# A change to a kernel

A Trainium2 kernel in raw Bass. Each change is traced through the code before it is run; then its result is given, and at the end why.

## The inputs

From the reference program:

~~~python
D_MODEL = 1024
BATCH = 1
SEQ = 256
DEPTH = 2
N_BRANCH = 4
BRANCH_WIDTH = 256
Q_BLOCK = 128
EPS = 1e-6
NEG_BIG = -1e30
DSA_HEADS = 4
DSA_HEAD_DIM = 64
DSA_Q_LATENT = 128
DSA_KV_LATENT = 128
IDX_HEADS = 8
IDX_DIM = 32
TOPK_MAX = 256
RWKV_HEADS = 4
RWKV_HEAD_DIM = 64
RWKV_LORA_W = 64
RWKV_LORA_A = 64
RWKV_LORA_G = 128
RWKV_GN_EPS = 64e-5
MLSTM_HEADS = 4
MLSTM_QK_DIM = 32
MLSTM_V_DIM = 64
MLSTM_CHUNK = 64
CONV_WIDTH = 4
GATE_SOFTCAP = 15.0
FOX_HEADS = 4
FOX_HEAD_DIM = 64
D_FF_DENSE = 2816
N_EXPERTS = 8
TOP_K_EXPERTS = 2
D_FF_EXPERT = 3584
N_DENSE_LAYERS = (DEPTH + 1) // 2
N_MOE_LAYERS = DEPTH // 2
DSA_SPLITS = (DSA_Q_LATENT, DSA_KV_LATENT, IDX_DIM, IDX_HEADS)
RWKV_WIDTH = RWKV_HEADS * RWKV_HEAD_DIM
RWKV_SPLITS = (RWKV_WIDTH, RWKV_WIDTH, RWKV_WIDTH, RWKV_LORA_W, RWKV_LORA_A, RWKV_LORA_G)
FOX_SPLITS = (FOX_HEADS * FOX_HEAD_DIM,) * 3 + (FOX_HEADS,)
GATE_SPLITS = (D_MODEL,) * N_BRANCH
D_IN = sum(GROUP_SPLITS)
~~~

The reference program's inputs, by name, type and shape:

~~~text
x: float32 [1, 256, 1024]
norm_mix_g: float32 [2, 1024]
w_in: float32 [2, 1024, 6964]
dsa_g_cq: float32 [2, 128]
dsa_g_ckv: float32 [2, 128]
dsa_g_kidx: float32 [2, 32]
dsa_w_uq: float32 [2, 128, 4, 128]
dsa_w_qidx: float32 [2, 128, 8, 32]
dsa_w_uv: float32 [2, 4, 128, 64]
rwkv_mu: float32 [2, 1024]
rwkv_w0: float32 [2, 256]
rwkv_w_up: float32 [2, 64, 256]
rwkv_a0: float32 [2, 256]
rwkv_a_up: float32 [2, 64, 256]
rwkv_g_up: float32 [2, 128, 256]
rwkv_k_k: float32 [2, 256]
rwkv_k_a: float32 [2, 256]
rwkv_r_k: float32 [2, 4, 64]
rwkv_ln_g: float32 [2, 256]
rwkv_ln_b: float32 [2, 256]
mlstm_conv_w: float32 [2, 4, 256]
mlstm_conv_b: float32 [2, 256]
mlstm_b_i: float32 [2, 4]
mlstm_b_f: float32 [2, 4]
mlstm_norm_g: float32 [2, 256]
fox_b_f: float32 [2, 4]
w_branch: float32 [2, 4, 256, 1024]
w_out: float32 [2, 1024, 1024]
norm_ffn_g: float32 [2, 1024]
ffn_w1: float32 [1, 1024, 2816]
ffn_w3: float32 [1, 1024, 2816]
ffn_w2: float32 [1, 2816, 1024]
moe_router: float32 [1, 1024, 8]
moe_w1: float32 [1, 8, 1024, 3584]
moe_w3: float32 [1, 8, 1024, 3584]
moe_w2: float32 [1, 8, 3584, 1024]
final_norm_g: float32 [1024]
~~~

## The kernel

This version passes the check below. Parts that the changes do not touch are left out, as marked.

~~~python
import numpy as np
import concourse.bass as bass
import concourse.mybir as mybir
F32 = mybir.dt.float32
F32R = mybir.dt.float32r
ALU = mybir.AluOpType
ACT = mybir.ActivationFunctionType
AX = mybir.AxisListType
P = 128
D = 1024
T = 256
TT = T // P
KC = D // P
LAYERS = 2
FF_DENSE = 2816
FF_EXPERT = 3584
EXPERTS = 8
# ... lines 18 to 34 left out
for _b, _n in enumerate(BRANCH_ORDER):
# ... lines 36 to 92 left out
EP_IN_BANK = [[n for n, b in EPISODES if b == k] for k in range(8)]
EP_NO = {n: EP_IN_BANK[b].index(n) for n, b in EPISODES}
# ... lines 95 to 99 left out
EXP_GROUPS = FF_EXPERT // 512
EXP_BLOCKS = FF_EXPERT // P
EXP_PIECES = 4 * EXP_GROUPS + EXP_BLOCKS // 2
# ... lines 103 to 109 stand in the diff
PLACE_RANK = [0, 4, 1, 5, 2, 6, 3, 7]
WIDE = [True, False, True, False, True, False, True, False]
HOLD = 96
THIRDS = HOLD // 32
PLACE_HOLDS = [HOLD if wide else P // 2 for wide in WIDE]
PLACE_MOST = [min(T, 2 * T // max(r, 1)) for r in PLACE_RANK]
OVER_PLACE = list(range(EXPERTS)) + [p for p in range(EXPERTS) if PLACE_MOST[p] > PLACE_HOLDS[p] + HOLD]
# ... lines 117 to 122 stand in the diff
    if n < PIECES:
        return EXPERT_SLOTS[(n - FIRST_EXPERT) % RING_EXPERT]
    return EXPERT_SLOTS[(n - PIECES) % RING_OVER]
RING_USES = []
for _n in range(PIECES + EXP_PIECES):
    RING_USES.append(1 + sum(ring_slot(_m) == ring_slot(_n) for _m in range(_n)))
SPLIT_GROUPS = [s for s in SCHEDULE if s in GROUPS or s.startswith("out")]
FIRST_OF = {}
# ... lines 131 to 150 left out
    at, out = 0, {}
# ... lines 152 to 158 left out
SMALL, N_SMALL = _columns([("w_uq", 512), ("w_qidx", 256), ("w_uv", 256), ("wa_up", 256), ("g_up", 256), ("router", 64),
# ... lines 160 to 166 left out
        at, n = CONST[name]
# ... lines 168 to 193 left out
def build(nc, x_in, stream, small_in, row_in, const_in, final_in, out):
    sems = {}
    def sem(name):
        if name not in sems:
            sems[name] = nc.alloc_semaphore(name)
        return sems[name]
    def sb(name, shape):
        return nc.alloc_sbuf_tensor(name, shape, F32)
    x = sb("resid", [P, TT, D])
    xn = sb("xn", [P, TT, D])
    small = sb("smalls", [P, N_SMALL])
# ... lines 205 to 207 left out
    place_i = nc.alloc_sbuf_tensor("place_i", [P, EXPERTS + OVERS], mybir.dt.int32)
    slab_at = -(-nc.sbuf_base // 32) * 32
    SLAB = (nc.sbuf_top - slab_at) // 32 * 8
    nc.alloc_sbuf_tensor("slab", [P, SLAB], F32)
    placed = [0]
    def place(name, shape, dtype):
        n = int(np.prod(shape[1:]))
        t = nc.alloc_sbuf_tensor_at(name, shape, dtype, offset=slab_at + 4 * placed[0])
        placed[0] += -(-n // 8) * 8
        assert placed[0] <= SLAB, (name, placed[0], SLAB)
        return t
    def both(name, shape):
        at = placed[0]
        plain = place(name, shape, F32)
        placed[0] = at
# ... lines 223 to 231 left out
    ARENA = SLAB - arena_at
    arena, arena_r = both("arena", [P, ARENA])
    placed[0] = placed_hT
    hT = place("hT", [P, KC, T], F32)
    placed[0] = arena_at
    high_dense = place("high_dense", [P, HIGH_DENSE - HIGH_MIX, PIECE], F32R)
    denseT_h = place("denseT_h", [P, DENSE_BLOCKS, T], F32R)
    denseT_l = place("denseT_l", [P, DENSE_BLOCKS, T], F32R)
    dsil = place("dsil", [P, 4, T], F32)
# ... lines 241 to 248 stand in the diff
    experts_at = placed[0] - arena_at
    def raw(n):
        i = ring_slot(n)
        if i < RING:
            return ring_a[:, i, :]
        return ring_b[:, i - RING, :] if i < RING + HIGH_MIX else ring_c[:, i - RING - HIGH_MIX, :]
# ... lines 255 to 259 left out
    def piece_in(n):
        return sem(f"piece{ring_slot(n)}_in")
    pb = [nc.alloc_psum_tensor(f"bank{i}", [P, 512], F32) for i in range(8)]
    ROUNDED = ("negtri", "pick", "ident")
    def c_(name):
        at, n = CONST[name]
        return const_r[:, at:at + n].bitcast(F32) if name in ROUNDED else const[:, at:at + n]
    def exact(name):
        at, n = CONST[name]
        return const_r[:, at:at + n]
    def s_(l, name):
        at, n = SMALL[name]
        return small[:, at:at + n]
    def r_(l, name):
        at, n = ROW[name]
        return row[:, at:at + n]
    top = [0]
    def area(*shape):
        n = int(np.prod(shape))
        a = arena[:, top[0]:top[0] + n]
        top[0] += n
        assert top[0] <= ARENA, top[0]
        if len(shape) == 2:
            a = a.rearrange("p (a b) -> p a b", a=shape[0])
        if len(shape) == 3:
            a = a.rearrange("p (a b c) -> p a b c", a=shape[0], b=shape[1])
        if len(shape) == 4:
            a = a.rearrange("p (a b c d) -> p a b c d", a=shape[0], b=shape[1], c=shape[2])
        return a
# ... lines 289 to 321 left out
    top[0] = shared
# ... lines 323 to 343 left out
    Ys, Yc, Yq = Wf, t0, cml
    rwkv_top = top[0]
    top[0] = max(attn_top, rwkv_top)
# ... lines 347 to 355 stand in the diff
    rtmp = area(TT, 64)
    over = area(8)
    of_expert = area(8, EXPERTS)
    of_place = area(8, EXPERTS + OVERS + 1)
    sits = area(EXPERTS, EXPERTS)
# ... lines 361 to 368 stand in the diff
        return pb[EP_BANK[name]]
    def full(eng, l, name):
        b = EP_BANK[name]
        eng.wait_ge(sem(f"bank{b}_full"), l * len(EP_IN_BANK[b]) + EP_NO[name] + 1)
    def drained(eng, l, name):
        b = EP_BANK[name]
        eng.wait_ge(sem(f"bank{b}_free"), l * len(EP_IN_BANK[b]) + EP_NO[name] + 1)
    def freed(name):
        return sem(f"bank{EP_BANK[name]}_free")
    def begin(eng, l, name):
        b = EP_BANK[name]
        before = l * len(EP_IN_BANK[b]) + EP_NO[name]
        if before:
            eng.wait_ge(sem(f"bank{b}_free"), before)
# ... lines 383 to 386 left out
    def tsl(tt):
        return slice(tt * P, tt * P + P)
# ... lines 389 to 391 left out
    def _(sp):
        sp.dma_start(x[:, :, :], x_in.rearrange("b (t p) d -> p (b t) d", p=P)).then_inc(sem("x_in"), 16)
        sp.dma_start(const[:, :], const_in).then_inc(sem("const_in"), 16)
        def load(n, before, i=None, step=0):
            src = stream[n] if i is None else stream[bass.ds(i * step + n, 1)].rearrange("a p n -> (a p) n")
            if before is not None:
                sp.wait_ge(sem("piece_used"), before + 1 if i is None else i * step + (before + 1))
            sp.dma_start(raw(n), src).then_inc(piece_in(n), 16)
        load(0, None)
        sp.dma_start(small[:, :], small_in[0]).then_inc(sem("small0_in"), 16)
        load(1, None)
        sp.dma_start(row[:, :], row_in[0:1, :].broadcast_to([P, N_ROW])).then_inc(sem("row0_in"), 16)
# ... lines 404 to 406 left out
        with sp.Fori(0, rounds) as i:
            for s in range(RING):
                load(RING + s, s, i, RING)
        for n in range(RING * (rounds + 1), FIRST_EXPERT):
            load(n, n - RING)
# ... lines 412 to 434 stand in the diff
                for j in range(EXP_PIECES):
                    load_placed(expert, j, PIECES + j, PIECES + j - RING_OVER, e)
        for tt in range(TT):
            sp.wait_ge(sem("out_ready"), tt + 1)
            sp.dma_start(out.rearrange("b (t p) d -> p (b t) d", p=P)[:, tt, :], xn[:, tt, :]).then_inc(sem("out_stored"), 16)
        sp.wait_ge(sem("out_stored"), 16 * TT)
    @block.tensor
    def _(pe):
        mm = nc.tensor.matmul
        pend = [0]
        ident = c_("ident")
        def smm(o, lhsT, rhs, start, stop):
            ins = mm(o, lhsT, rhs, start=start, stop=stop)
            if pend[0]:
                ins.then_inc(sem("piece_used"), pend[0])
                pend[0] = 0
            return ins
        def arrived(n, e=None):
            uses = 16 * RING_USES[n]
            pe.wait_ge(piece_in(n), uses if e is None else e * (16 * EXP_PIECES // RING_OVER) + uses)
# ... lines 455 to 463 left out
        def hparts(k, cols=slice(0, T)):
            return hT_h[:, k, cols], hT_l[:, k, cols]
        def fm_part(o, n0, kk, at, width, first=True, last=True):
            is_split(n0 + kk)
            for k in range(4):
                _, ins = parts(o, wparts(n0 + kk, k, 512, slice(at, at + width)), hparts(4 * kk + k),
                               first and kk == 0 and k == 0, last and kk == 1 and k == 3)
            return ins
        def tm_part(o, n0, kk, tt, at=0, width=512, first=True, last=True):
            is_split(n0 + kk)
            for k in range(4):
                _, ins = parts(o, hparts(4 * kk + k, tsl(tt)), wparts(n0 + kk, k, 512, slice(at, at + width)),
# ... lines 476 to 478 left out
        def quarter(l, step):
            q = quarters.get((l, step), 0)
            quarters[l, step] = q + 1
            n0 = FIRST_OF[l, step]
# ... lines 483 to 500 left out
                ins.then_inc(sem("piece_used"), 1)
# ... lines 502 to 705 left out
            def turn(ep, src):
                begin(pe, l, ep)
                for tt in range(TT):
                    for blk in range(2):
                        ins = nc.tensor.transpose(bank(ep)[:, tt * 256 + blk * P:tt * 256 + blk * P + P], src(blk, tt), ident)
                ins.then_inc(filled(ep), 1)
# ... lines 712 to 914 left out
        def dense():
            drained(pe, 0, "norm_ffn1")
            for g in range(DENSE_GROUPS):
                base = 0 if g % 2 else 4
                blocks = range(4 * g, min(4 * g + 4, DENSE_BLOCKS))
                for w in range(2):
                    n0 = FIRST_DENSE + 4 * g + 2 * w
                    for b in blocks:
                        if w == 0 and b >= 8:
                            pe.wait_ge(sem("dense_mul"), b - 7)
                        for k in range(KC):
# ... lines 926 to 930 left out
                            first, last = parts(pb[base + b % 4][:, w * T:w * T + T], wparts(n0 + k // 4, k % 4, 512, slice(c, c + P)),
                                                (hT_h[:, k, :], hT_l[:, k, :]), k == 0, k == KC - 1)
                            if b == blocks[-1] and k == 4:
                                first.then_inc(sem("piece_used"), 1)
# ... lines 935 to 937 left out
            for c in range(DENSE_BLOCKS // 2):
# ... lines 939 to 943 left out
                for tt in range(TT):
                    for k in range(2):
                        b = 2 * c + k
                        for half in range(2):
                            _, last = parts(pb[4 + 2 * tt + half][:, :], (denseT_h[:, b, tsl(tt)], denseT_l[:, b, tsl(tt)]),
# ... lines 949 to 958 left out
        def route():
# ... lines 960 to 967 left out
            mm(pb[5][:, 0:E1], c_("before"), took[:, 0, :], start=True, stop=True)
            mm(pb[5][:, E1:2 * E1], c_("ones")[:, 0:P], took[:, 0, :], start=True, stop=False)
# ... lines 970 to 998 stand in the diff
                    for q in range(4):
                        ins = smm(pb[bank0 + r // 2][32 * q:32 * q + 32, 256 * (r % 2):256 * (r % 2) + 256],
# ... lines 1001 to 1094 stand in the diff
        done = [0]
        def link(ins):
            done[0] += 1
            ins.then_inc(sem("act_chain"), 1)
            act_e.wait_ge(sem("act_chain"), done[0])
        def split_hi(n, used=None):
            act_e.wait_ge(piece_in(n), 16 * RING_USES[n])
            if used is not None:
                act_e.wait_ge(sem("piece_used"), used + 1)
            a(high(n), raw(n), ACT.Copy).then_inc(sem("split_hi"), 1)
# ... lines 1105 to 1299 left out
        for l in range(LAYERS):
            for s in SCHEDULE:
                following = next_split(l, s) if s in SPLIT_GROUPS else None
# ... lines 1303 to 1311 left out
            if l == 0:
# ... lines 1313 to 1318 left out
                def dense_high(g):
                    for b in range(4 * g, min(4 * g + 4, DENSE_BLOCKS)):
                        act_e.wait_ge(sem("dense_mul"), b + 1)
                        a(denseT_h[:, b, :], dsil[:, b % 4, :], ACT.Copy).then_inc(sem("dense_high"), 1)
# ... lines 1323 to 1329 left out
                        dense_high(g - 1)
        act_e.wait_ge(sem("top2_gap"), 1)
        a(rtmp[:, :, 34:35], rtmp[:, :, 33:34], ACT.Exp).then_inc(sem("top2_exp"), 1)
# ... lines 1333 to 1352 stand in the diff
                for q in range(2, 4):
# ... lines 1354 to 1384 stand in the diff
            link(a(hT_flat[tt], x[:, tt, :], ACT.Square, accum_out=stat[:, tt:tt + 1]))
            a(stat[:, 2 + tt:3 + tt], stat[:, tt:tt + 1], ACT.Sqrt, bias=c_("eps"), scale=1.0 / D).then_inc(sem("norm_std"), 1)
    @block.vector
    def _(ve):
        v = nc.vector
        done = [0]
        def link(ins):
            done[0] += 1
            ins.then_inc(sem("vec_chain"), 1)
            ve.wait_ge(sem("vec_chain"), done[0])
        def tt_(o, i0, i1, op):
            return v.tensor_tensor(o, i0, i1, op)
        def ts(o, i0, s1, op0, s2=None, op1=ALU.bypass):
            return v.tensor_scalar(o, i0, s1, s2, op0, op1)
# ... lines 1399 to 1430 left out
        def row_max(l, eps, max_sem, nmax):
            for i, ep in enumerate(eps):
                tt = i // 2
                full(ve, l, ep)
                first = 2 * (i % 2) if ep[0] == "d" else i % 2
# ... lines 1436 to 1815 left out
        for tt in range(TT):
# ... lines 1817 to 1827 left out
        for tt in range(TT):
# ... lines 1829 to 1836 left out
        for tt in range(TT):
            ins = tt_(rtmp[:, tt, 0:8], took[:, tt, 0:8], rtmp[:, tt, 56:64], ALU.subtract)
        link(ins)
        for tt in range(TT):
            ins = ts(weight[:, tt, 0:8], rtmp[:, tt, 0:8], rtmp[:, tt, 37:38], ALU.mult)
        link(ins)
        for tt in range(TT):
            ins = stt(weight[:, tt, 0:8], rtmp[:, tt, 56:64], rtmp[:, tt, 36:37], weight[:, tt, 0:8], ALU.mult, ALU.add)
        link(ins)
        ve.wait_ge(sem("ranks"), 1)
        link(v.tensor_copy(rank[:, :, :], pb[5][:, 0:2 * E1].rearrange("p (t e) -> p t e", t=TT)))
        def places():
# ... lines 1849 to 1852 left out
            v.tensor_copy(of_expert[:, 6, :], c_("iota")[:, 0:EXPERTS])
# ... lines 1854 to 1863 left out
            v.tensor_copy(place_i[:, 0:EXPERTS], of_place[:, 6, 0:EXPERTS]).then_inc(sem("placed"), 1)
# ... lines 1865 to 1868 left out
        g_ffn = s_(1, "g_ffn")
        def overs():
            link(v.tensor_copy(of_place[:, :, EXPERTS:2 * EXPERTS], of_place[:, :, 0:EXPERTS]))
            for i in range(EXPERTS, OVERS):
                at = EXPERTS + i
                ins = v.tensor_copy(of_place[:, :, at:at + 1], of_place[:, :, OVER_PLACE[i]:OVER_PLACE[i] + 1])
            if OVERS > EXPERTS:
                link(ins)
# ... lines 1877 to 1911 stand in the diff
                ve.wait_ge(sem(tag + "scattered"), s * 4 + (2 * tt + half + 1))
                tt_(x[:, tt, cols], x[:, tt, cols], pb[4 + half][:, :], ALU.add).then_inc(sem(tag + "added"), 1)
# ... lines 1914 to 1958 stand in the diff
        for tt in range(TT):
            ve.wait_ge(sem("norm_std"), TT * 2 * LAYERS + tt + 1)
            link(v.reciprocal(stat[:, 4 + tt:5 + tt], stat[:, 2 + tt:3 + tt]))
            stt(xn[:, tt, :], x[:, tt, :], stat[:, 4 + tt:5 + tt], final_g, ALU.mult, ALU.mult).then_inc(sem("out_ready"), 1)
    @block.gpsimd
    def _(gp):
        lt = LQ.rearrange("p h t n -> p (h t) n")[:, :, 0:P]
        lvl = c_("level").rearrange("p (a b) -> p a b", a=6)
        for l in range(LAYERS):
            if l == 0:
                gp.wait_ge(sem("const_in"), 16)
            else:
                drained(gp, l - 1, "norm_ffn3")
                gp.dma_start(small[:, :], small_in[l]).then_inc(sem(f"small{l}_in"), 16)
                gp.dma_start(row[:, :], row_in[l:l + 1, :].broadcast_to([P, N_ROW])).then_inc(sem(f"row{l}_in"), 16)
            drained(gp, l, "rLT3")
            for j in range(1, 6):
                if j >= 3:
                    full(gp, l, f"rZ{j - 2}_1")
# ... lines 1978 to 1984 stand in the diff
    f = {k: np.ascontiguousarray(a) for k, a in inputs.items()}
    pieces = np.zeros((PIECES, P, PIECE), np.float32)
    def columns(n, w):
        v = w.reshape(2, 4, P, w.shape[1]).transpose(0, 2, 1, 3)
        pieces[n:n + 2].reshape(2, P, 4, 512)[:, :, :, :w.shape[1]] = v
# ... lines 1990 to 2020 left out
    small = np.zeros((LAYERS, P, N_SMALL), np.float32)
    def put(l, name, value, rows_=slice(None)):
        at, width = SMALL[name]
# ... lines 2024 to 2034 left out
        for name, src in (("w0", "rwkv_w0"), ("a0", "rwkv_a0"), ("k_k", "rwkv_k_k"), ("k_a", "rwkv_k_a"),
                          ("r_k", "rwkv_r_k"), ("ln_g", "rwkv_ln_g"), ("ln_b", "rwkv_ln_b"), ("conv_b", "mlstm_conv_b")):
            put(l, name, f[src][l].reshape(2, P).T)
        put(l, "conv_w", f["mlstm_conv_w"][l].reshape(8, P).T)
        for at, src in ((0, "mlstm_b_i"), (32, "mlstm_b_f"), (64, "fox_b_f")):
# ... lines 2040 to 2054 left out
~~~

## The check

Each version is built for the chip and then run in the instruction-level simulator with its race detector on. The run must end, and the outputs must be finite and agree with the reference within bounds. A version can fail by a data race, a semaphore race, a deadlock, NaN or inf, wrong values, a read of memory that it has not written, or a refusal by the build. The simulator fills memory that was never written with NaN and refuses most reads of bytes that still belong to an earlier tile.

## Change 1, to the kernel above

~~~diff
--- before.py
+++ after.py
@@ -103,7 +103,7 @@
 FIRST_DENSE = MIX_PIECES
 FIRST_EXPERT = 2 * MIX_PIECES + DENSE_PIECES
 PIECES = FIRST_EXPERT + EXPERTS * EXP_PIECES
-RING, RING_EXPERT, RING_OVER = 5, 17, 14
+RING, RING_EXPERT, RING_OVER = 5, 16, 14
 HIGH_MIX, HIGH_DENSE = 2, 4
 assert EXP_PIECES % RING_OVER == 0
 EXPERT_SLOTS = [(FIRST_EXPERT + i) % RING for i in range(RING)] + list(range(RING, RING_EXPERT))
@@ -117,6 +117,28 @@
 OVER_FROM = PLACE_HOLDS + [PLACE_HOLDS[p] + HOLD for p in OVER_PLACE[EXPERTS:]]
 assert all(PLACE_MOST[p] <= f + HOLD for p, f in list(zip(OVER_PLACE, OVER_FROM))[EXPERTS:])
 OVERS = len(OVER_PLACE)
+UP, DOWN = "up", "down"
+TURNS = []
+for _p in range(EXPERTS // 2):
+    _lead = 4 if _p == 0 else 0
+    _wide = [(UP, True, g) for g in range(EXP_GROUPS)] + [(DOWN, True, g) for g in range(EXP_GROUPS)]
+    _narrow = [(UP, False, g) for g in range(EXP_GROUPS)] + [(DOWN, False, g) for g in range(EXP_GROUPS)]
+    _pair = _wide[:_lead]
+    for _w, _n in zip(_wide[_lead:] + [None] * _lead, _narrow):
+        _pair += [_t for _t in ((_n, _w) if _lead else (_w, _n)) if _t]
+    TURNS.append(_pair)
+AHEAD = 16
+TURN_AT, TURN_UP = [], []
+_at = _up = 0
+for _pair in TURNS:
+    TURN_AT.append([])
+    TURN_UP.append([])
+    for _kind, _, _ in _pair:
+        TURN_AT[-1].append(_at)
+        TURN_UP[-1].append(_up)
+        _at += 4 if _kind == UP else 2
+        _up += _kind == UP
+PAIR_UPS = 2 * EXP_GROUPS
 def ring_slot(n):
     if n < FIRST_EXPERT:
         return n % RING
@@ -241,8 +263,8 @@
     placed[0] = placed_high
     ring_b = place("ring_b", [P, HIGH_MIX, PIECE], F32)
     hsel = place("hsel", [P, KC, HOLD], F32)
+    hsel_n = place("hsel_n", [P, KC, P // 2], F32)
     actT = place("actT", [P, EXP_BLOCKS, HOLD], F32)
-    pickT = place("pickT", [P, T], F32)
     assert placed[0] <= arena_at
     placed[0] = arena_at
     ring_c = place("ring_c", [P, RING_EXPERT - RING - HIGH_MIX, PIECE], F32)
@@ -347,9 +369,10 @@
     mtmp = area(512)
     top[0] = experts_at
     sil, act = (area(2, 128 * THIRDS) for _ in range(2))
-    pick = area(TT, HOLD)
-    pickg = area(TT, P)
-    yexp = area(D)
+    actT_n = area(EXP_BLOCKS, P // 2)
+    pick, pickg, pick_n, pickg_n = area(TT, HOLD), area(TT, HOLD), area(TT, P // 2), area(TT, P)
+    pickT, pickT_n = area(T), area(T)
+    yexp, yexp_n = area(D), area(512)
     rank = area(TT, EXPERTS + 1)
     took = area(TT, EXPERTS + 1)
     weight = area(TT, EXPERTS + 1)
@@ -361,8 +384,10 @@
     placing = yexp[:, 0:512].rearrange("p (q a e) -> p q a e", q=8, a=EXPERTS)
     outranks = yexp[:, 512:512 + EXPERTS * EXPERTS].rearrange("p (a e) -> p a e", a=EXPERTS)
     key, ranked = over[:, 0:8], rtmp[:, 0, 0:8]
-    assert top[0] <= ARENA - D
-    final_g = arena[:, ARENA - D:ARENA]
+    assert top[0] <= ARENA
+    final_g = ring_c[:, RING_EXPERT - RING - HIGH_MIX - 1, 0:D]
+    LAST_USE = max(m for m in range(EXPERTS * EXP_PIECES) if m % RING_EXPERT == RING_EXPERT - 1)
+    assert RING_OVER < RING_EXPERT
     def bank2(name, n=T):
         return pb[EP_BANK[name]][:, :].rearrange("p (a b) -> p a b", a=512 // n)
     def bank(name):
@@ -412,23 +437,28 @@
         def load_placed(p, j, n, before, e=None):
             if before is not None:
                 sp.wait_ge(sem("piece_used"), before + 1 if e is None else e * EXP_PIECES + (before + 1))
-            sp.dma_start(raw(n), stream[bass.ds(p * EXP_PIECES + (FIRST_EXPERT + j), 1)].rearrange("a p n -> (a p) n"))\
-              .then_inc(piece_in(n), 16)
-        for n in range(FIRST_EXPERT, FIRST_EXPERT + RING - 1):
-            load(n, n - RING)
-        drained(sp, 1, "out1b")
-        for n in range(FIRST_EXPERT + RING - 1, FIRST_EXPERT + EXP_PIECES):
-            load(n, n - RING_EXPERT if n >= FIRST_EXPERT + RING_EXPERT else None)
-        sp.wait_ge(sem("placed"), 1)
-        for i in range(1, EXPERTS):
-            expert = sp.value_load(place_i[0:1, i:i + 1], min_val=0, max_val=EXPERTS - 1)
-            for j in range(EXP_PIECES):
-                n = FIRST_EXPERT + i * EXP_PIECES + j
-                load_placed(expert, j, n, n - RING_EXPERT)
+            src = stream[FIRST_EXPERT + j] if p is None else stream[bass.ds(p * EXP_PIECES + (FIRST_EXPERT + j), 1)].rearrange("a p n -> (a p) n")
+            sp.dma_start(raw(n), src).then_inc(piece_in(n), 16)
+        for p, pair in enumerate(TURNS):
+            experts = [None, None]
+            if p:
+                experts = [sp.value_load(place_i[0:1, 2 * p + i:2 * p + i + 1], min_val=0, max_val=EXPERTS - 1) for i in range(2)]
+            for t, (kind, wide, g) in enumerate(pair):
+                for i in range(4 if kind == UP else 2):
+                    m = TURN_AT[p][t] + i
+                    n = FIRST_EXPERT + m
+                    if m == RING - 1:
+                        drained(sp, 1, "out1b")
+                    if m == AHEAD:
+                        sp.wait_ge(sem("placed"), 1)
+                        experts[1] = sp.value_load(place_i[0:1, 1:2], min_val=0, max_val=EXPERTS - 1)
+                    before = n - RING if m < RING - 1 else n - RING_EXPERT if m >= RING_EXPERT else None
+                    load_placed(experts[0 if wide else 1], 4 * g + i if kind == UP else 4 * EXP_GROUPS + 2 * g + i, n, before)
         sp.wait_ge(sem("over_known"), 1)
         more = sp.value_load(over_i[0:1, 0:1], min_val=0, max_val=1)
         with sp.If(more > 0):
-            sp.wait_ge(sem("main_down"), EXPERTS)
+            sp.wait_ge(sem("main_down"), EXPERTS // 2)
+            sp.wait_ge(sem("main_down_n"), EXPERTS // 2)
             sp.wait_ge(sem("over_placed"), 1)
             with sp.Fori(0, OVERS) as e:
                 expert = sp.value_load(place_i[0:1, bass.ds(e + EXPERTS, 1)], min_val=0, max_val=EXPERTS - 1)
@@ -970,29 +1000,26 @@
             mm(pb[5][:, E1:2 * E1], c_("before"), took[:, 1, :], start=False, stop=True)
             mm(pb[5][:, 2 * E1:3 * E1], c_("ones")[:, 0:P], took[:, 0, :], start=True, stop=False)
             mm(pb[5][:, 2 * E1:3 * E1], c_("ones")[:, 0:P], took[:, 1, :], start=False, stop=True).then_inc(sem("ranks"), 1)
-        def gather(tag, wide):
+        def gather(tag, wide, bank0, chosen):
             width = HOLD if wide else P // 2
-            for b in range(2):
-                for j in range(4):
-                    k = 4 * b + j
-                    for tt in range(TT):
-                        ins = mm(pb[2 + b][:, j * width:j * width + width], xn[:, tt, k * P:k * P + P], pick[:, tt, 0:width],
-                                 start=tt == 0, stop=tt == 1)
-                ins.then_inc(sem(tag + "gathered"), 1)
-            width = HOLD if wide else P
+            here = 4 if wide else KC
+            for k in range(KC):
+                at = k % here * width
+                for tt in range(TT):
+                    ins = mm(pb[bank0 + k // here][:, at:at + width], xn[:, tt, k * P:k * P + P], chosen[:, tt, :],
+                             start=tt == 0, stop=tt == 1)
+                if k % here == here - 1:
+                    ins.then_inc(sem(tag + "gathered"), 1)
+        def turn_weights(tag, bank_, at, chosen):
+            width = chosen.shape[2]
             for tt in range(TT):
-                ins = nc.tensor.transpose(pb[7][0:width, tsl(tt)], pickg[:, tt, 0:width], ident)
-            ins.then_inc(sem(tag + "gathered"), 1)
-        def scatter(tag, s, wide, tt):
-            for half in range(2):
-                if tt == 1:
-                    pe.wait_ge(sem(tag + "added"), s * 4 + (half + 1))
-                if wide:
-                    ins = mm(pb[4 + half][:, :], pickT[0:HOLD, tsl(tt)], yexp[0:HOLD, half * 512:half * 512 + 512], start=True, stop=True)
-                else:
-                    hs = slice(64 * half, 64 * half + 64)
-                    ins = mm(pb[4 + half][:, :], pickT[hs, tsl(tt)], yexp[hs, 0:512], start=True, stop=True)
-                ins.then_inc(sem(tag + "scattered"), 1)
+                ins = nc.tensor.transpose(pb[bank_][0:width, at + tt * P:at + tt * P + P], chosen[:, tt, :], ident)
+            ins.then_inc(sem(tag + "turned_weights"), 1)
+        def scatter_wide(half, tt, alone):
+            return mm(pb[4 + half][:, :], pickT[0:HOLD, tsl(tt)], yexp[0:HOLD, half * 512:half * 512 + 512], start=True, stop=alone)
+        def scatter_narrow(half, tt):
+            hs = slice(64 * half, 64 * half + 64)
+            return mm(pb[4 + half][:, :], pickT_n[hs, tsl(tt)], yexp_n[hs, :], start=False, stop=True)
         def side_by_side(bank0, lhsT, rhs, wide, first, last):
             if wide:
                 for r in range(THIRDS):
@@ -1001,94 +1028,152 @@
                                   lhsT[:, 32 * r:32 * r + 32], rhs[:, 256 * q:256 * q + 256], first and r % 2 == 0, last and r != 0)
             else:
                 for half in range(2):
-                    ins = smm(pb[bank0][64 * half:64 * half + 64, :], lhsT[:, 0:64], rhs[:, 512 * half:512 * half + 512], first, last)
+                    ins = smm(pb[bank0][64 * half:64 * half + 64, :], lhsT, rhs[:, 512 * half:512 * half + 512], first, last)
             return ins
-        def up(tag, first, wide, k, g, e):
-            if g >= 2:
-                pe.wait_ge(sem(tag + "act"), k * EXP_GROUPS + (g - 1))
+        def up(tag, n0, wide, bank0, e=None):
+            chosen = hsel if wide else hsel_n
             for c in range(KC):
-                n = first + 4 * g + c // 2
+                n = n0 + c // 2
                 if c % 2 == 0:
                     arrived(n, e)
-                ins = side_by_side(2 * (g % 2), hsel[:, c, :], raw(n).rearrange("p (k n) -> p k n", k=2)[:, c % 2, :],
+                ins = side_by_side(bank0, chosen[:, c, :], raw(n).rearrange("p (k n) -> p k n", k=2)[:, c % 2, :],
                                    wide, c == 0, c == KC - 1)
                 if c == KC - 1:
                     ins.then_inc(sem(tag + "up"), 1)
                     pend[0] = 1
                 elif c % 2:
                     ins.then_inc(sem("piece_used"), 1)
-        def turn(tag, wide, k, g):
-            pe.wait_ge(sem(tag + "act"), k * EXP_GROUPS + (g + 1))
+        def turn(tag, wide, i):
+            for j in range(THIRDS if wide else 2):
+                ins = nc.tensor.transpose(pb[6][:, j * P:j * P + P], act[:, i, j * P:j * P + P], ident)
+            ins.then_inc(sem(tag + "turned"), 1)
+        def down(tag, n0, wide, g, e=None):
+            for i in range(2):
+                n = n0 + i
+                arrived(n, e)
+                for k in range(2):
+                    b = 4 * g + 2 * i + k
+                    at = b if wide else 4 * (b // 4) + 2 * (b % 2) + b % 4 // 2
+                    ins = side_by_side(4 if wide else 7, (actT if wide else actT_n)[:, at, :],
+                                       raw(n).rearrange("p (k n) -> p k n", k=2)[:, k, :], wide, b == 0, b == EXP_BLOCKS - 1)
+                if i == 0:
+                    ins.then_inc(sem("piece_used"), 1)
+            if g == EXP_GROUPS - 1:
+                ins.then_inc(sem(tag + "down" if wide else tag + "down_n"), 1)
+                pend[0] = 1
+            else:
+                ins.then_inc(sem("piece_used"), 1)
+        def scatter_pair(p, tt):
+            for half in range(2):
+                if tt == 1:
+                    pe.wait_ge(sem("main_added"), p * 4 + half + 1)
+                scatter_wide(half, tt, False)
+                scatter_narrow(half, tt).then_inc(sem("main_scattered"), 1)
+        def yexp_ready(p):
+            pe.wait_ge(sem("main_yexp"), p + 1)
+            pe.wait_ge(sem("main_yexp_more"), p + 1)
+            pe.wait_ge(sem("main_yexp_n"), p + 1)
+        def gather_pair(p):
+            pe.wait_ge(sem("main_pick"), p + 1)
+            if p:
+                pe.wait_ge(sem("main_act"), p * PAIR_UPS)
+                pe.wait_ge(sem("main_pickT"), p)
+            gather("main_", True, 0, pick)
+            gather("main_", False, 2, pick_n)
+            turn_weights("main_", 3, 0, pickg)
+            turn_weights("main_", 3, T, pickg_n)
+        def experts_pair(p):
+            last_up = max(t for t, turn_ in enumerate(TURNS[p]) if turn_[0] == UP)
+            for t, (kind, wide, g) in enumerate(TURNS[p]):
+                n0, u = FIRST_EXPERT + TURN_AT[p][t], TURN_UP[p][t]
+                if kind == UP:
+                    if g == 0:
+                        pe.wait_ge(sem("main_hsel" if wide else "main_hsel_n"), p + 1)
+                    if u == 1:
+                        pe.wait_ge(sem("main_hsel_n"), 1)
+                        pe.wait_ge(sem("main_pickT"), 1)
+                    if u >= 2:
+                        pe.wait_ge(sem("main_act"), u - 1)
+                    up("main_", n0, wide, 2 * (u % 2))
+                else:
+                    if g == 0 and wide and p:
+                        pe.wait_ge(sem("main_added"), 4 * p)
+                    if g == 0 and not wide and p:
+                        pe.wait_ge(sem("main_yexp_n"), p)
+                    done = 1 + [(k, w, j) for _, (k, w, j) in enumerate(TURNS[p]) if k == UP].index((UP, wide, g)) + p * PAIR_UPS
+                    pe.wait_ge(sem("main_actT"), done)
+                    down("main_", n0, wide, g)
+                if t and TURNS[p][t - 1][0] == UP:
+                    before = TURN_UP[p][t - 1]
+                    pe.wait_ge(sem("main_act"), before + 1)
+                    if before:
+                        pe.wait_ge(sem("main_actT"), before)
+                    turn("main_", TURNS[p][t - 1][1], before % 2)
+                if p and t < TT:
+                    if t == 0:
+                        yexp_ready(p - 1)
+                    scatter_pair(p - 1, t)
+                if t == last_up + 1 and p + 1 < len(TURNS):
+                    gather_pair(p + 1)
+        def over_gather():
+            gather("over_", True, 2, pick)
+            turn_weights("over_", 7, 0, pickg)
+        def over_scatter(s, tt):
+            for half in range(2):
+                if tt == 1:
+                    pe.wait_ge(sem("over_added"), s * 4 + (half + 1))
+                scatter_wide(half, tt, True).then_inc(sem("over_scattered"), 1)
+        def over_turn(k, g):
+            pe.wait_ge(sem("over_act"), k * EXP_GROUPS + (g + 1))
             if g >= 1:
-                pe.wait_ge(sem(tag + "actT"), k * EXP_GROUPS + g)
-            for j in range(THIRDS if wide else 2):
-                ins = nc.tensor.transpose(pb[6][:, j * P:j * P + P], act[:, g % 2, j * P:j * P + P], ident)
-            ins.then_inc(sem(tag + "turned"), 1)
-        def down(tag, first, wide, k, e):
-            for c in range(EXP_BLOCKS // 2):
-                n = first + 4 * EXP_GROUPS + c
-                arrived(n, e)
-                if c % 2 == 0:
-                    pe.wait_ge(sem(tag + "actT"), k * EXP_GROUPS + (c // 2 + 1))
-                for i in range(2):
-                    b = 2 * c + i
-                    at = b if wide else 4 * (b // 4) + 2 * (b % 2) + b % 4 // 2
-                    ins = side_by_side(4, actT[:, at, :], raw(n).rearrange("p (k n) -> p k n", k=2)[:, i, :],
-                                       wide, b == 0, b == EXP_BLOCKS - 1)
-                if c < EXP_BLOCKS // 2 - 1:
-                    ins.then_inc(sem("piece_used"), 1)
-            ins.then_inc(sem(tag + "down"), 1)
-            pend[0] = 1
-        def yexp_ready(tag, s, wide, o):
-            pe.wait_ge(sem(tag + "yexp"), s + 1)
-            if wide:
-                pe.wait_ge(sem(tag + "yexp_more"), o + 1)
-        def expert(tag, first, wide, before, after, k, s, o, e=None):
-            pe.wait_ge(sem(tag + "hsel"), k + 1)
-            up(tag, first, wide, k, 0, e)
-            if s is not None:
-                yexp_ready(tag, s, before, o)
-                scatter(tag, s, before, 0)
-            up(tag, first, wide, k, 1, e)
-            turn(tag, wide, k, 0)
-            if s is not None:
-                scatter(tag, s, before, 1)
-            for g in range(2, EXP_GROUPS):
-                up(tag, first, wide, k, g, e)
-                turn(tag, wide, k, g - 1)
-            if after is not None:
-                pe.wait_ge(sem(tag + "pick"), k + 2)
-                pe.wait_ge(sem(tag + "pickT"), k + 1)
-                gather(tag, after)
-            turn(tag, wide, k, EXP_GROUPS - 1)
-            if s is not None:
-                pe.wait_ge(sem(tag + "added"), s * 4 + 4)
-            down(tag, first, wide, k, e)
+                pe.wait_ge(sem("over_actT"), k * EXP_GROUPS + g)
+            turn("over_", True, g % 2)
+        def over_yexp(s):
+            pe.wait_ge(sem("over_yexp"), s + 1)
+            pe.wait_ge(sem("over_yexp_more"), s + 1)
+        def over_expert(e):
+            pe.wait_ge(sem("over_hsel"), e + 1)
+            for g in range(EXP_GROUPS):
+                if g >= 2:
+                    pe.wait_ge(sem("over_act"), e * EXP_GROUPS + (g - 1))
+                up("over_", PIECES + 4 * g, True, 2 * (g % 2), e)
+                if g:
+                    over_turn(e, g - 1)
+                if g < TT:
+                    if g == 0:
+                        over_yexp(e)
+                    over_scatter(e, g)
+            pe.wait_ge(sem("over_pick"), e + 2)
+            pe.wait_ge(sem("over_pickT"), e + 1)
+            over_gather()
+            over_turn(e, EXP_GROUPS - 1)
+            pe.wait_ge(sem("over_added"), e * 4 + 4)
+            for g in range(EXP_GROUPS):
+                pe.wait_ge(sem("over_actT"), e * EXP_GROUPS + (g + 1))
+                down("over_", PIECES + 4 * EXP_GROUPS + 2 * g, True, g, e)
         route()
-        pe.wait_ge(sem("main_pick"), 1)
-        gather("main_", WIDE[0])
-        for i in range(EXPERTS):
-            expert("main_", FIRST_EXPERT + i * EXP_PIECES, WIDE[i], WIDE[i - 1] if i else None,
-                   WIDE[i + 1] if i + 1 < EXPERTS else None, i, i - 1 if i else None, sum(WIDE[:i - 1]) if i else None)
-        yexp_ready("main_", EXPERTS - 1, WIDE[-1], sum(WIDE[:-1]))
+        gather_pair(0)
+        for p in range(len(TURNS)):
+            experts_pair(p)
+        yexp_ready(len(TURNS) - 1)
         for tt in range(TT):
-            scatter("main_", EXPERTS - 1, WIDE[-1], tt)
+            scatter_pair(len(TURNS) - 1, tt)
         pe.wait_ge(sem("over_known"), 1)
         more = pe.value_load(over_i[0:1, 0:1], min_val=0, max_val=1)
         with pe.If(more > 0):
             pe.wait_ge(sem("over_ready"), 1)
             pe.wait_ge(sem("over_pick"), 1)
-            gather("over_", True)
+            over_gather()
             for half in range(2):
                 ins = mm(pb[4 + half][:, :], yexp[:, 0:P], yexp[:, 0:512], start=True, stop=True)
             ins.then_inc(sem("over_down"), 1)
             pend[0] = 1
             with pe.Fori(0, OVERS) as e:
-                expert("over_", PIECES, True, True, True, e, e, e, e)
+                over_expert(e)
             pend[0] = 0
-            yexp_ready("over_", OVERS, True, OVERS)
+            over_yexp(OVERS)
             for tt in range(TT):
-                scatter("over_", OVERS, True, tt)
+                over_scatter(OVERS, tt)
     @block.scalar
     def _(act_e):
         a = nc.scalar.activation
@@ -1333,20 +1418,16 @@
         def sides(at, wide, w):
             cols = pb[at][:, :].rearrange("p (a w n) -> p a w n", a=2, w=2)[:, :, w, :]
             return [(slice(0, 256), cols)] + ([(slice(256, 384), pb[at + 1][:, w * P:w * P + P].unsqueeze(1))] if wide else [])
-        def silu(tag, wide, k, g):
-            act_e.wait_ge(sem(tag + "up"), k * EXP_GROUPS + (g + 1))
-            if g >= 2:
-                act_e.wait_ge(sem(tag + "act"), k * EXP_GROUPS + (g - 1))
-            for to, cols in sides(2 * (g % 2), wide, 0):
-                ins = a(sil[:, g % 2, to].rearrange("p (a n) -> p a n", n=P), cols, ACT.Silu)
+        def silu(tag, wide, i):
+            for to, cols in sides(2 * i, wide, 0):
+                ins = a(sil[:, i, to].rearrange("p (a n) -> p a n", n=P), cols, ACT.Silu)
             ins.then_inc(sem(tag + "silu"), 1)
-        def turned(tag, wide, k, g):
-            act_e.wait_ge(sem(tag + "turned"), k * EXP_GROUPS + (g + 1))
+        def turned(tag, wide, g):
             if wide:
                 a(actT[:, 4 * g:4 * g + 4, :].rearrange("p b (r n) -> p r b n", r=THIRDS),
                   pb[6][:, 0:P * THIRDS].rearrange("p (r b n) -> p r b n", r=THIRDS, b=4), ACT.Copy).then_inc(sem(tag + "actT"), 1)
             else:
-                a(actT[:, 4 * g:4 * g + 4, 0:64], pb[6][:, 0:256].rearrange("p (b n) -> p b n", b=4), ACT.Copy).then_inc(sem(tag + "actT"), 1)
+                a(actT_n[:, 4 * g:4 * g + 4, :], pb[6][:, 0:256].rearrange("p (b n) -> p b n", b=4), ACT.Copy).then_inc(sem(tag + "actT"), 1)
         def yexp_more(tag, s):
             act_e.wait_ge(sem(tag + "down"), s + 1)
             for r in range(THIRDS):
@@ -1354,31 +1435,47 @@
                     ins = a(yexp[32 * r:32 * r + 32, 256 * q:256 * q + 256],
                             pb[4 + r // 2][32 * q:32 * q + 32, 256 * (r % 2):256 * (r % 2) + 256], ACT.Copy)
             ins.then_inc(sem(tag + "yexp_more"), 1)
-        def expert(tag, wide, before, k, s):
-            if before:
-                yexp_more(tag, s)
-            for g in range(EXP_GROUPS + 1):
-                if g >= 1:
-                    silu(tag, wide, k, g - 1)
-                if g >= 2:
-                    turned(tag, wide, k, g - 2)
-                if g == 2:
-                    if s is not None:
-                        act_e.wait_ge(sem(tag + "scattered"), s * 4 + 4)
-                    act_e.wait_ge(sem(tag + "gathered"), k * 3 + 3)
-                    width = HOLD if wide else P
-                    a(pickT[0:width, :], pb[7][0:width, 0:T], ACT.Copy).then_inc(sem(tag + "pickT"), 1)
-            turned(tag, wide, k, EXP_GROUPS - 1)
-        for i in range(EXPERTS):
-            expert("main_", WIDE[i], WIDE[i - 1] if i else None, i, i - 1 if i else None)
-        if WIDE[-1]:
-            yexp_more("main_", EXPERTS - 1)
+        def weights_in(p):
+            act_e.wait_ge(sem("main_turned_weights"), 2 * p + 2)
+            a(pickT[0:HOLD, :], pb[3][0:HOLD, 0:T], ACT.Copy)
+            a(pickT_n, pb[3][:, T:2 * T], ACT.Copy).then_inc(sem("main_pickT"), 1)
+        weights_in(0)
+        for p, pair in enumerate(TURNS):
+            if p:
+                yexp_more("main_", p - 1)
+            for t, (kind, wide, g) in enumerate(pair):
+                u = TURN_UP[p][t]
+                if kind == UP:
+                    act_e.wait_ge(sem("main_up"), u + 1)
+                    if u >= 2:
+                        act_e.wait_ge(sem("main_act"), u - 1)
+                    silu("main_", wide, u % 2)
+                if t and pair[t - 1][0] == UP:
+                    act_e.wait_ge(sem("main_turned"), TURN_UP[p][t - 1] + 1)
+                    turned("main_", pair[t - 1][1], pair[t - 1][2])
+                if p and t == TT:
+                    act_e.wait_ge(sem("main_scattered"), 4 * p)
+                    weights_in(p)
+        yexp_more("main_", len(TURNS) - 1)
         act_e.wait_ge(sem("over_known"), 1)
         more = act_e.value_load(over_i[0:1, 0:1], min_val=0, max_val=1)
         with act_e.If(more > 0):
             act_e.wait_ge(sem("over_ready"), 1)
             with act_e.Fori(0, OVERS) as e:
-                expert("over_", True, True, e, e)
+                yexp_more("over_", e)
+                for g in range(EXP_GROUPS + 1):
+                    if g < EXP_GROUPS:
+                        act_e.wait_ge(sem("over_up"), e * EXP_GROUPS + (g + 1))
+                        if g >= 2:
+                            act_e.wait_ge(sem("over_act"), e * EXP_GROUPS + (g - 1))
+                        silu("over_", True, g % 2)
+                    if g >= 1:
+                        act_e.wait_ge(sem("over_turned"), e * EXP_GROUPS + g)
+                        turned("over_", True, g - 1)
+                    if g == 2:
+                        act_e.wait_ge(sem("over_scattered"), e * 4 + 4)
+                        act_e.wait_ge(sem("over_turned_weights"), e + 1)
+                        a(pickT[0:HOLD, :], pb[7][0:HOLD, 0:T], ACT.Copy).then_inc(sem("over_pickT"), 1)
             yexp_more("over_", OVERS)
         for tt in range(TT):
             act_e.wait_ge(sem("x_fed"), TT + tt + 1)
@@ -1877,35 +1974,39 @@
             v.tensor_copy(place_i[:, EXPERTS:EXPERTS + OVERS], of_place[:, 6, EXPERTS:EXPERTS + OVERS]).then_inc(sem("over_placed"), 1)
             link(tt_(of_place[:, 0:2, EXPERTS:EXPERTS + OVERS], of_place[:, 0:2, EXPERTS:EXPERTS + OVERS],
                      c_("over_from").unsqueeze(1).broadcast_to([P, TT, OVERS]), ALU.subtract))
-        def choose(tag, wide, at):
+        def choose(wide, at):
             iota = c_("iota")[:, 0:HOLD if wide else 64]
-            width = HOLD if wide else 64
             for tt in range(TT):
                 ranks, tooks, weights = (of_place[:, q + tt, at] for q in (0, 2, 4))
-                ts(pick[:, tt, 0:width], iota, ranks, ALU.is_equal, tooks, ALU.mult)
+                ts((pick if wide else pick_n)[:, tt, :], iota, ranks, ALU.is_equal, tooks, ALU.mult)
                 if wide:
-                    ins = ts(pickg[:, tt, 0:width], iota, ranks, ALU.is_equal, weights, ALU.mult)
+                    ins = ts(pickg[:, tt, :], iota, ranks, ALU.is_equal, weights, ALU.mult)
                 else:
-                    ins = ts(pickg[:, tt, :].rearrange("p (a b) -> p a b", a=2), iota.unsqueeze(1).broadcast_to([P, 2, 64]),
+                    ins = ts(pickg_n[:, tt, :].rearrange("p (a b) -> p a b", a=2), iota.unsqueeze(1).broadcast_to([P, 2, 64]),
                              ranks, ALU.is_equal, weights, ALU.mult)
-            ins.then_inc(sem(tag + "pick"), 1)
-        def hsel_in(tag, wide, k):
-            width = HOLD if wide else 64
+            return ins
+        def hsel_wide(tag, bank0):
             for b in range(2):
-                ve.wait_ge(sem(tag + "gathered"), k * 3 + (b + 1))
-                ins = tt_(hsel[:, 4 * b:4 * b + 4, 0:width], pb[2 + b][:, 0:4 * width].rearrange("p (a b) -> p a b", a=4),
-                          g_ffn[:, 4 * b:4 * b + 4].unsqueeze(2).broadcast_to([P, 4, width]), ALU.mult)
+                ins = tt_(hsel[:, 4 * b:4 * b + 4, :], pb[bank0 + b][:, 0:4 * HOLD].rearrange("p (a b) -> p a b", a=4),
+                          g_ffn[:, 4 * b:4 * b + 4].unsqueeze(2).broadcast_to([P, 4, HOLD]), ALU.mult)
             ins.then_inc(sem(tag + "hsel"), 1)
-        def yexp_in(tag, s, wide):
+        def hsel_pair(p):
+            ve.wait_ge(sem("main_gathered"), 3 * p + 2)
+            hsel_wide("main_", 0)
+            ve.wait_ge(sem("main_gathered"), 3 * p + 3)
+            tt_(hsel_n[:, :, :], pb[2][:, :].rearrange("p (a b) -> p a b", a=KC), g_ffn.unsqueeze(2).broadcast_to([P, KC, 64]), ALU.mult)\
+                .then_inc(sem("main_hsel_n"), 1)
+        def yexp_in(tag, s):
             ve.wait_ge(sem(tag + "down"), s + 1)
-            if wide:
-                for r in range(THIRDS):
-                    for q in range(2):
-                        ins = v.tensor_copy(yexp[32 * r:32 * r + 32, 256 * q:256 * q + 256],
-                                            pb[4 + r // 2][32 * q:32 * q + 32, 256 * (r % 2):256 * (r % 2) + 256])
-            else:
-                ins = v.tensor_copy(yexp[:, 0:512], pb[4][:, :])
+            for r in range(THIRDS):
+                for q in range(2):
+                    ins = v.tensor_copy(yexp[32 * r:32 * r + 32, 256 * q:256 * q + 256],
+                                        pb[4 + r // 2][32 * q:32 * q + 32, 256 * (r % 2):256 * (r % 2) + 256])
             ins.then_inc(sem(tag + "yexp"), 1)
+        def yexp_pair(p):
+            yexp_in("main_", p)
+            ve.wait_ge(sem("main_down_n"), p + 1)
+            v.tensor_copy(yexp_n, pb[7][:, :]).then_inc(sem("main_yexp_n"), 1)
         def add(tag, s, tt):
             for half in range(2):
                 cols = slice(half * 512, half * 512 + 512)
@@ -1914,45 +2015,56 @@
         def sides(at, wide, w):
             cols = pb[at][:, :].rearrange("p (a w n) -> p a w n", a=2, w=2)[:, :, w, :]
             return [(slice(0, 256), cols)] + ([(slice(256, 384), pb[at + 1][:, w * P:w * P + P].unsqueeze(1))] if wide else [])
-        def gate_up(tag, wide, k, g):
-            ve.wait_ge(sem(tag + "silu"), k * EXP_GROUPS + (g + 1))
-            for to, cols in sides(2 * (g % 2), wide, 1):
-                ins = tt_(act[:, g % 2, to].rearrange("p (a n) -> p a n", n=P), sil[:, g % 2, to].rearrange("p (a n) -> p a n", n=P), cols, ALU.mult)
+        def gate_up(tag, wide, i):
+            for to, cols in sides(2 * i, wide, 1):
+                ins = tt_(act[:, i, to].rearrange("p (a n) -> p a n", n=P), sil[:, i, to].rearrange("p (a n) -> p a n", n=P), cols, ALU.mult)
             ins.then_inc(sem(tag + "act"), 1)
-        def expert(tag, wide, before, k, s, following):
-            hsel_in(tag, wide, k)
-            if s is not None:
-                yexp_in(tag, s, before)
-            for g in range(1, EXP_GROUPS + 1):
-                gate_up(tag, wide, k, g - 1)
-                if s is not None and g <= TT:
-                    add(tag, s, g - 1)
-                if g == 4:
-                    following()
-        def choose_place(i):
-            if i < EXPERTS:
-                choose("main_", WIDE[i], slice(i, i + 1))
+        def choose_pair(p):
+            choose(True, slice(2 * p, 2 * p + 1))
+            choose(False, slice(2 * p + 1, 2 * p + 2)).then_inc(sem("main_pick"), 1)
+        def choose_over(at):
+            choose(True, bass.ds(at, 1)).then_inc(sem("over_pick"), 1)
         places()
-        choose_place(0)
+        choose_pair(0)
         overs()
-        for i in range(EXPERTS):
-            expert("main_", WIDE[i], WIDE[i - 1] if i else None, i, i - 1 if i else None, lambda: choose_place(i + 1))
-        yexp_in("main_", EXPERTS - 1, WIDE[-1])
+        hsel_pair(0)
+        for p, pair in enumerate(TURNS):
+            if p:
+                yexp_pair(p - 1)
+            for t, (kind, wide, g) in enumerate(pair):
+                if kind == UP:
+                    ve.wait_ge(sem("main_silu"), TURN_UP[p][t] + 1)
+                    gate_up("main_", wide, TURN_UP[p][t] % 2)
+                if p and t < TT:
+                    add("main_", p - 1, t)
+                if t == 8 and p + 1 < len(TURNS):
+                    ve.wait_ge(sem("main_turned_weights"), 2 * p + 2)
+                    choose_pair(p + 1)
+            if p + 1 < len(TURNS):
+                hsel_pair(p + 1)
+        yexp_pair(len(TURNS) - 1)
         for tt in range(TT):
-            add("main_", EXPERTS - 1, tt)
+            add("main_", len(TURNS) - 1, tt)
         more = ve.value_load(over_i[0:1, 0:1], min_val=0, max_val=1)
         with ve.If(more > 0):
-            ve.wait_ge(sem("main_added"), 4 * EXPERTS)
-            def choose_over(at):
-                choose("over_", True, bass.ds(at, 1))
+            ve.wait_ge(sem("main_added"), 2 * EXPERTS)
             v.memset(yexp[:, :], 0.0).then_inc(sem("over_ready"), 1)
             choose_over(EXPERTS)
             with ve.Fori(0, OVERS) as e:
-                expert("over_", True, True, e, e, lambda: choose_over(ve.snap(e + (EXPERTS + 1))))
-            yexp_in("over_", OVERS, True)
+                ve.wait_ge(sem("over_gathered"), e * 2 + 2)
+                hsel_wide("over_", 2)
+                yexp_in("over_", e)
+                for g in range(EXP_GROUPS):
+                    ve.wait_ge(sem("over_silu"), e * EXP_GROUPS + (g + 1))
+                    gate_up("over_", True, g % 2)
+                    if g < TT:
+                        add("over_", e, g)
+                    if g == 3:
+                        choose_over(ve.snap(e + (EXPERTS + 1)))
+            yexp_in("over_", OVERS)
             for tt in range(TT):
                 add("over_", OVERS, tt)
-        ve.wait_ge(sem("main_added"), 4 * EXPERTS)
+        ve.wait_ge(sem("main_added"), 2 * EXPERTS)
         for tt in range(TT):
             v.tensor_copy(stat[:, 136 + tt:137 + tt], c_("one")).then_inc(sem("x_fed"), 1)
         ve.wait_ge(sem("final_in"), 16)
@@ -1978,7 +2090,7 @@
                 for cs in CHUNKS:
                     ins = nc.gpsimd.tensor_tensor(levd[j % 2][cs, :, :], lt[cs, :, cs], lvl[cs, j:j + 1, :].broadcast_to([64, 8, 64]), ALU.mult)
                 ins.then_inc(sem("rw_level"), 1)
-        drained(gp, 1, "out1b")
+        gp.wait_ge(sem("piece_used"), FIRST_EXPERT + LAST_USE + 1)
         gp.dma_start(final_g, final_in.broadcast_to([P, D])).then_inc(sem("final_in"), 16)
     ctx_block.__exit__(None, None, None)
 def lay_out(inputs):
~~~

### Trace

1. The hunks, in order.
 - Constants: RING_EXPERT goes from 17 to 16; TURNS, TURN_AT, TURN_UP, AHEAD and PAIR_UPS are new.
 - Placement: hsel_n is added and the old pickT leaves the region before the arena.
 - Arena: actT_n, pick_n, pickg_n, pickT, pickT_n and yexp_n are added. final_g moves to the last slot of ring_c, and LAST_USE is new.
 - SP: loads follow TURNS.
 - PE: paired gathers into banks 0-3, downs in banks 4, 5 and 7, and one accumulated scatter per pair.
 - ACT and DVE: matching loops; main_down_n, main_yexp_n, main_hsel_n and main_turned_weights are new.
 - Pool: the final_g DMA waits on piece_used instead of out1b.

2. Do the piece numbers agree? Each expert has 7*4 + 14 = 42 pieces. Pair 0 starts with wide ups 0-3, m = 0..15, then narrow up 0 at m = 16, then wide up 4 at m = 20. Pairs 1 to 3 alternate wide and narrow, starting at m = 84, 168 and 252. The last turn is narrow down 6, m = 334 and 335. SP and PE both use TURN_AT. At m = 16, SP waits for placed and loads experts[1], exactly before its first use.

3. Are slots reused early? EXPERT_SLOTS has 16 entries. For m >= 16 the wait is piece m - 16, the same slot. For the over ring, main piece 320 + j last fills slot j for j < 14, and the load waits for piece 322 + j, which is later. No early overwrite follows.

4. Banks at the start of pair 0. Up u = 0 writes banks 0 and 1 after main_hsel >= 1. Up u = 1 writes banks 2 and 3, where narrow hsel and both turned weights lie. It is held by `pe.wait_ge(sem("main_hsel_n"), 1)` and `pe.wait_ge(sem("main_pickT"), 1)`. From u = 2 on, `main_act >= u - 1` covers both readers, since DVE's act follows the silu.

5. Banks at a middle pair. gather_pair(1) waits main_act >= 14 and main_pickT >= 1. In pair 1, u = 14 waits main_hsel >= 2, and u = 15 waits main_hsel_n >= 2 and writes bank 2 only. Wide ups keep even u there, so bank 3 is not overwritten before weights_in(1) at t = 2. Closed.

6. Can the pair handoff lock up? In pair 1, PE does up 14, then needs yexp, yexp_more and yexp_n. DVE does hsel_pair(1), then yexp_pair(0); ACT starts with yexp_more(0). None needs a later PE turn. At t = 1 PE waits main_added 1 and 2, which DVE supplies after t = 0's gate_up. At t = 2 ACT waits main_scattered 4, already issued by PE at t = 1. No cycle.

7. Is the joined scatter numerically right? The wide matmul opens the bank with start=True, and the narrow one has start=False with the same columns and all 128 output partitions. By the Trainium skill's PSUM page the second adds where the bits are set, so the sums are right. The narrow lhsT and rhs both start at partition 64*half, so the contraction rows match. Narrow gather fills bank 2 with 8 blocks of 64 columns; each block closes before the next start=True clears bits, so only completed data is left behind.

8. DVE overwrites of pick and pickg: choose_pair(p + 1) waits main_turned_weights >= 2p + 2. The earlier gather matmuls precede those transposes on PE, and the skill's TensorE page says matmuls complete in program order. Closed. pickT is rewritten only after main_scattered >= 4p.

9. Space: the arena names grow by actT_n 1792, yexp_n 512, pickT and pickT_n 512, pickg_n 256 and pick_n 128, less 64 for pickg. That is 3136 floats, against 1024 from the ring and 1024 from final_g: net 1088 floats, 4352 bytes. The available total sits in omitted lines, so this remains an open small risk.

10. Pool's new wait is `gp.wait_ge(sem("piece_used"), FIRST_EXPERT + LAST_USE + 1)`. The main pieces are 0..335 and 335 % 16 = 15, so LAST_USE = 335. The threshold is FIRST_EXPERT + 336 = PIECES. Slot 15 is ring_c index 8, so the address and LAST_USE agree. Who supplies the last increment?

11. piece_used counts used pieces: a load waits for before + 1. In `up`, the last piece sets `pend[0] = 1`, delivered by the next smm. In `down` with g = 6, piece i = 0 increments at once; the last matmul of i = 1 increments main_down or main_down_n, and `pend[0] = 1` defers its piece count. For wide down 6 of pair 3, m = 332 and 333, the deferred one is delivered by the first smm of narrow down 6. For that narrow down, m = 334 increments at once and m = 335 stays pending.

12. Is there a later smm? experts_pair(3) makes no gather_pair, and its t < TT scatters are past. After the loop come yexp_ready(3) and scatter_pair(3, 0) and (3, 1), which call `mm`, not `smm`. So piece_used rests at PIECES - 1. The next smm is inside `with pe.If(more > 0)`, in the first over_expert's up.

13. With more = 0 nothing delivers the count. Pool waits for PIECES with PIECES - 1 present. The final_in DMA is never issued; DVE stops at `ve.wait_ge(sem("final_in"), 16)`, out_ready never rises, and SP waits for it. The earlier code waited for out1b and never needed the pending increment. Its over loads did need it, but only inside the branch that supplies it.

14. With more = 1, over_expert's first smm carries the pending one and the threshold is met; slot 15 is outside the 14 over slots, so final_g is safe. Which branch the check takes depends on routing counts: it is skipped when expert 0 and the three largest of the other experts hold at most 96 tokens each and the remaining four at most 64. That is not printed, though the holds appear sized so the main pass suffices.

15. Forecast: the riskiest places in the pair schedule close. The missing last increment stops every schedule whenever the over branch is skipped, and it outranks the small space doubt. A hang on Pool's piece_used wait is expected; a pass remains only if the test routing overflows.

Verdict before the run: it deadlocks (chance of passing: 17 in 100).

### Result

The version deadlocked.

~~~text
DeadlockException: Deadlock detected!
simulate(): machine quiescent with 5 timeline(s) still parked — deadlock:
  The program has branches, so an instruction said to be still to come may never run.
  Core 0: PL is stuck at I-18656 (DMACopy, kernel.py:2094): piece_used (Sem109) is 442 and must be >= 443. PE I-14164 (Matmult, kernel.py:477) would have added 1, but PE has gone past it and it hasn't run.
  Core 0: ACT is stuck at I-18664 (EventSemaphore, just after kernel.py:1483): barrier_Pool_Activation_PE_DVE_SP_release (Sem97) is 0 and must be >= 1. PL I-18673 (EventSemaphore) would add 4, but comes 4 instructions after I-18656, where PL is stuck.
  Core 0: SP is stuck at I-3108 (DMACopy, kernel.py:469): out_ready (Sem127) is 0 and must be >= 1. DVE I-18616 (TensorScalarPtr, kernel.py:1497) would add 1, but comes 2 instructions after I-18613, where DVE is stuck; 1 more instruction would add to it.
  Core 0: PE is stuck at I-18666 (EventSemaphore, just after kernel.py:1019): barrier_Pool_Activation_PE_DVE_SP_release (Sem97) is 0 and must be >= 1. PL I-18673 (EventSemaphore) would add 4, but comes 4 instructions after I-18656, where PL is stuck.
  Core 0: DVE is stuck at I-18613 (EventSemaphore, just before kernel.py:2073): final_in (Sem234) is 0 and must be >= 16. PL I-18656 (DMACopy, kernel.py:2094) would add 16, but PL is stuck at it.
~~~

## Trying a fix

Steps 11 to 13 found this fault. PL's DMACopy sees piece_used at 442 and needs 443, which is PIECES; the missing increment, for m = 335, sits on the next `smm`, inside `with pe.If(more > 0)`, which has not run. DVE's final_in and SP's out_ready stall behind it. The narrow down's existing main_down_n completion supplies the proof.

~~~diff
--- before.py
+++ after.py
@@ -387,5 +387,4 @@
     assert top[0] <= ARENA
     final_g = ring_c[:, RING_EXPERT - RING - HIGH_MIX - 1, 0:D]
-    LAST_USE = max(m for m in range(EXPERTS * EXP_PIECES) if m % RING_EXPERT == RING_EXPERT - 1)
     assert RING_OVER < RING_EXPERT
     def bank2(name, n=T):
@@ -2091,5 +2090,5 @@
                     ins = nc.gpsimd.tensor_tensor(levd[j % 2][cs, :, :], lt[cs, :, cs], lvl[cs, j:j + 1, :].broadcast_to([64, 8, 64]), ALU.mult)
                 ins.then_inc(sem("rw_level"), 1)
-        gp.wait_ge(sem("piece_used"), FIRST_EXPERT + LAST_USE + 1)
+        gp.wait_ge(sem("main_down_n"), EXPERTS // 2)
         gp.dma_start(final_g, final_in.broadcast_to([P, D])).then_inc(sem("final_in"), 16)
     ctx_block.__exit__(None, None, None)
~~~

The fourth main_down_n increment sits on the last matmul that reads piece 335, in both routing branches, so final_g cannot overwrite a slot still in use. The over ring leaves slot 15 alone. No space or other count changes. PE and ACT had already reached the final barrier, so the remaining risk is a race or wrong values in the last normalization, or wrong expert sums not yet compared. Chance of passing: 89 in 100.

The patched version passed the check.

The run confirms that the patched version ends and agrees with the reference on the routing that skips the over branch; it was not run on a chip. The forecast's "in both routing branches" holds by the code, but only that branch ran. The patch cures the fault, adds no order beyond what slot 15 needs and gives up no part of the change. The pending count still goes undelivered there, but nothing waits for it.

## Why change 1 failed

The rule comes from the code: a wait needs an increment on the path that runs. Before the change Pool waited on `out1b`, and `assert top[0] <= ARENA - D` kept the arena's last `D` floats free for `final_g`, so no ring slot had to be finished first. A chip would hang too; the Trainium skill's page on debugging hangs lists unsatisfiable semaphore waits as a cause.

The trace in hindsight. Steps 11 to 13 decided it, and 14 rightly left the branch open; the result shows it skipped. Step 9 is false: "1024 from the ring" and "net 1088 floats, 4352 bytes". A piece is 2048 floats, since `rearrange("p (k n) -> p k n", k=2)` gives rows that `side_by_side` slices to column 1024. The net growth is 3136 - 2048 - 1024 = 64 floats, 256 bytes. The total still rests on left-out lines, but the build went through, so that doubt is settled. Step 14's case of more = 1 was not run, in the failing version or in the patched version.

To carry over. When a new wait needs the full count of a semaphore whose last increment is deferred to a later instruction, find that instruction and check that it runs on every path on which the wait runs; here the wait ran on both paths and the instruction only inside the conditional branch.
